# A change to a kernel

A Trainium2 kernel in Tile. Each change is traced through the code before it is run; then its result is given, and at the end why.

## The inputs

From the reference program:

~~~python
D_MODEL = 1024
BATCH = 1
SEQ = 1024
DEPTH = 2
DEC_BATCH = 8
DEC_SEQ = 1
PAST_LEN = 1024
PAGE_SIZE = 128
N_META = 16
HEAD_DIM = 64
ATT_WIDTH = D_MODEL // 2
ATT_HEADS = ATT_WIDTH // HEAD_DIM
ATT_KV_HEADS = ATT_HEADS // 4
KV_WIDTH = ATT_KV_HEADS * HEAD_DIM
WINDOW = 128
ATT_BLOCK = 128
ROPE_THETA = 10000.0
S5_WIDTH = D_MODEL // 4
S5_GROUP_CH = 16
S5_GROUPS = S5_WIDTH // S5_GROUP_CH
S5_STATE = 64
SSD_WIDTH = D_MODEL // 4
SSD_HEAD_DIM = 64
SSD_HEADS = SSD_WIDTH // SSD_HEAD_DIM
SSD_GROUPS = 2
SSD_STATE = 64
SSD_CONV = 4
SSD_CHUNK = 128
SSD_CONV_DIM = SSD_WIDTH + 2 * SSD_GROUPS * SSD_STATE
MIX_WIDTH = ATT_WIDTH + S5_WIDTH + SSD_WIDTH
N_IN = ATT_WIDTH + 2 * KV_WIDTH + S5_WIDTH + SSD_WIDTH + SSD_CONV_DIM + SSD_HEADS
FFN_HIDDEN = ((8 * D_MODEL + 3 * 256 - 1) // (3 * 256)) * 256
NORM_EPS = 1e-6
kernel_name = "hymba_swa_s5_ssd_decoder_step"
F32 = jnp.float32
_first_inputs = setup_inputs
_narrow_inputs = setup_inputs
~~~

The reference program's inputs, by name, type and shape:

~~~text
x_prompt: float32 [1, 1024, 1024]
x_sample: float32 [8, 1, 1024]
cache_k: float32 [2, 8, 128, 2, 64]
cache_v: float32 [2, 8, 128, 2, 64]
state_s5_re: float32 [2, 8, 16, 64]
state_s5_im: float32 [2, 8, 16, 64]
state_ssd_conv: float32 [2, 8, 3, 512]
state_ssd: float32 [2, 8, 4, 64, 64]
meta_tokens: float32 [16, 1024]
ln1_g: float32 [2, 1024]
w_in: float32 [2, 1024, 1796]
attn_sinks: float32 [2, 8]
attn_out_g: float32 [2, 512]
s5_a_re: float32 [2, 16, 64]
s5_a_im: float32 [2, 16, 64]
s5_log_dt: float32 [2, 16]
s5_b_re: float32 [2, 16, 64, 16]
s5_b_im: float32 [2, 16, 64, 16]
s5_c_re: float32 [2, 16, 16, 64]
s5_c_im: float32 [2, 16, 16, 64]
s5_d: float32 [2, 256]
s5_glu_w: float32 [2, 256, 256]
s5_glu_b: float32 [2, 256]
s5_out_g: float32 [2, 256]
ssd_conv_w: float32 [2, 4, 512]
ssd_conv_b: float32 [2, 512]
ssd_dt_bias: float32 [2, 4]
ssd_a_log: float32 [2, 4]
ssd_d: float32 [2, 4]
ssd_norm_g: float32 [2, 256]
w_out: float32 [2, 1024, 1024]
ln2_g: float32 [2, 1024]
w_gate: float32 [2, 1024, 2816]
w_up: float32 [2, 1024, 2816]
w_down: float32 [2, 2816, 1024]
lnf_g: float32 [1024]
~~~

## The kernel

This version passes the check below. Parts that the changes do not touch are left out, as marked.

~~~python
import math
from contextlib import ExitStack
import concourse.bass as bass
import concourse.tile as tile
from concourse import mybir
F32 = mybir.dt.float32
F32R = mybir.dt.float32r
BF16 = mybir.dt.bfloat16
AF = mybir.ActivationFunctionType
ALU = mybir.AluOpType
AX = mybir.AxisListType
PSUM = bass.MemoryType.PSUM
DRAM = bass.MemoryType.DRAM
D = 1024
NMETA = 16
SEQ = 1024
NDEC = 8
NTOK = NMETA + SEQ + NDEC
DEPTH = 2
FH = 2816
NHID = FH // 128
TH = (528, 520)
T0 = (0, 528)
NPR = (528, 512)
CH = (((0, 264), (264, 528)), ((0, 264), (264, 520)))
CHN = (((16, 272), (272, 528)), CH[1])
NK8 = (66, 64)
HGROUPS = ((0, 8), (8, 16), (16, 22))
EPS = 1e-6
MT = ["xs0", "xs1", "B", "C", "dt", "u0", "u1", "k", "v", "q0", "q1", "q2", "q3", "z0", "z1"]
def build(ctx, tc, A):
    nc = tc.nc
    V, S, G, PE = nc.vector, nc.scalar, nc.gpsimd, nc.tensor
    cst = ctx.enter_context(tc.tile_pool(name="cst", bufs=1))
    hlp = ctx.enter_context(tc.tile_pool(name="hlp", bufs=8))
    hhp = ctx.enter_context(tc.tile_pool(name="hhp", bufs=8))
    wp = ctx.enter_context(tc.tile_pool(name="wp", bufs=3))
    stp = ctx.enter_context(tc.tile_pool(name="stp", bufs=3))
    ftp = ctx.enter_context(tc.tile_pool(name="ftp", bufs=2))
    slp = ctx.enter_context(tc.tile_pool(name="slp", bufs=28))
    smp = ctx.enter_context(tc.tile_pool(name="smp", bufs=16))
    kvp = ctx.enter_context(tc.tile_pool(name="kvp", bufs=1))
    big = ctx.enter_context(tc.tile_pool(name="big", bufs=2, space=PSUM))
    mxp = ctx.enter_context(tc.tile_pool(name="mxp", bufs=6, space=PSUM))
    drp = ctx.enter_context(tc.tile_pool(name="drp", bufs=1, space=DRAM))
    uid = [0]
    def nm(s):
        uid[0] += 1
        return f"{s}_{uid[0]}"
    lend = {"from": "s", "half": None, "psum": "o"}
    PSB = {"o": 3, "a": 3}
    def slot():
        if lend["from"] == "hl":
            t = lend["half"]
            if t is not None:
                lend["half"] = None
                return t
            t = hlp.tile([128, 2, 528], F32R, tag="hl", name=nm("hs"))
            lend["half"] = t[:, 1].bitcast(F32)
            return t[:, 0].bitcast(F32)
        return slp.tile([128, 528], F32, tag="s", name=nm("s"))
    def rounded2():
        if lend["from"] == "hl":
            t = hlp.tile([128, 2, 528], F32R, tag="hl", name=nm("hr"))
            return t[:, 0], t[:, 1]
        return [slp.tile([128, 528], F32R, tag="s", name=nm("r")) for _ in range(2)]
    def together(*jobs):
        alive = list(jobs)
        while alive:
            for job in list(alive):
                g, lend["from"], lend["psum"] = job
                if next(g, job) is job:
                    alive.remove(job)
        lend.update({"from": "s", "half": None, "psum": "o"})
    def steps(g, n):
        for _ in range(n):
            next(g, None)
    def one_by_one(*jobs):
        for g in jobs:
            together((g, "s", "o"))
    def small():
        return smp.tile([128, 64], F32, tag="m" + lend["psum"], name=nm("m"), bufs=8)
    def pbig():
        return big.tile([128, 512], F32, tag="b", name=nm("pb"))
    def pmx():
        return mxp.tile([128, 512], F32, tag="x" + lend["psum"], name=nm("px"), bufs=PSB[lend["psum"]])
    def dram(shape, s):
        return drp.tile(shape, F32, tag=nm("d" + s), name=nm("d" + s))
    def const(shape, s, dt=F32):
        return cst.tile(shape, dt, tag=nm("c" + s), name=nm("c" + s))
    def load(out, in_):
        nc.sync.dma_start(out=out, in_=in_)
    evn = [0]
    def evac(out, in_):
        evn[0] += 1
        if evn[0] % 2:
            S.copy(out, in_)
        else:
            V.tensor_copy(out, in_)
# ... lines 100 to 115 left out
    def load_consts():
        load(tri, A["tri"])
        load(kvsel, A["kvsel"])
        load(mask, A["mask"])
    def par(name, l=None):
        o, n = po[name]
        if l is None:
            return pk[:, o:o + n]
        n //= DEPTH
        return pk[:, o + l * n:o + (l + 1) * n]
    x = [None, None]
    def load_x(hf):
        x[hf] = [slp.tile([128, 528], F32, tag="s", name=nm("x")) for k in range(8)]
        for c0, c1 in CH[hf]:
            for k in range(8):
                load(x[hf][k][:, c0:c1], A["xt"][k, :, T0[hf] + c0:T0[hf] + c1])
    def weights(src, nk, parts=1):
        raw = wp.tile([128, 8, 128], F32, tag="wr", name=nm("wr"), bufs=2)
        with tc.high_priority(offset=3000):
            load(raw[:, 0:nk], src)
        wh = wp.tile([128, 8, 128], F32R, tag="wh", name=nm("wh"))
        wl = wp.tile([128, 8, 128], F32R, tag="wl", name=nm("wl"))
        cuts = [nk * i // parts for i in range(parts + 1)]
        for a, b in zip(cuts, cuts[1:]):
            S.copy(wh[:, a:b], raw[:, a:b])
        for a, b in zip(cuts, cuts[1:]):
            V.tensor_sub(wl[:, a:b], raw[:, a:b], wh[:, a:b].bitcast(F32))
        return wh, wl
    def weights_dt(l, mi):
        raw = wp.tile([128, 8, 128], F32, tag="wr", name=nm("wr"), bufs=2)
        with tc.high_priority(offset=3000):
            load(raw, A["w_in"][l, mi])
        wh = wp.tile([128, 8, 128], F32R, tag="wh", name=nm("wh"))
        S.copy(wh, raw)
        wl = wp.tile([128, 8, 128], F32R, tag="wl", name=nm("wl"))
        S.copy(wl, raw)
        V.tensor_sub(wl[:, :, 32:36], raw[:, :, 0:4], wh[:, :, 0:4].bitcast(F32))
        return wh, wl
    def split(dst, cols, src, eng=None):
        h, l = dst[:, 0, cols], dst[:, 1, cols]
        S.copy(h, src)
        (eng or V).tensor_sub(l, src, h.bitcast(F32))
    def mm3(ps, w, acts, c0, c1):
        wh, wl = w
        n = len(acts)
        for k in range(n):
            ah, al = acts[k][:, 0, c0:c1], acts[k][:, 1, c0:c1]
            PE.matmul(ps, wh[:, k, :], ah, start=(k == 0), stop=False)
            PE.matmul(ps, wh[:, k, :], al, start=False, stop=False)
            PE.matmul(ps, wl[:, k, :], ah, start=False, stop=(k == n - 1))
    def rstd_of(tiles, c0, c1, nfeat, scale2, out=None):
        n = c1 - c0
        acc = None
        for t in tiles:
            acc = add_square(acc, t[:, c0:c1], n)
        return rstd_sum(acc, n, scale2 / nfeat, out)
    def add_square(acc, t, n, eng=None):
        sq = ftp.tile([128, 264], F32, tag="sq", name=nm("sq"), bufs=4)
        S.activation(sq[:, :n], t, AF.Square)
        if acc is None:
            return sq
        (eng or G).tensor_tensor(acc[:, :n], acc[:, :n], sq[:, :n], ALU.add)
        return acc
    def rstd_sum(acc, n, scale, out=None):
        rs = ftp.tile([128, 264], F32, tag="rs", name=nm("rs")) if out is None else out
        S.copy(rs[:, :n], rstd_rows(acc, n, scale))
        return rs
    def rstd_diag(acc, n, scale):
        nb = -(-n // 128)
        w = n // nb
        ps = pmx()
        for j in range(nb):
            PE.matmul(ps[0:w, 504 + j:505 + j], acc[:, j * w:j * w + w], ones[:, 0:1], start=True, stop=True)
        sm = small()[0:w, 0:nb]
        S.activation(sm, ps[0:w, 504:504 + nb], AF.Sqrt, bias=epst[0:w, 0:1], scale=scale)
        V.reciprocal(sm, sm)
        dg = ftp.tile([128, 264], F32, tag="dg", name=nm("dg"))
        V.tensor_mul(dg[0:w, :n].rearrange("p (j q) -> p j q", j=nb), ident[0:w, 0:w].unsqueeze(1).to_broadcast([w, nb, w]),
                     sm.unsqueeze(2).to_broadcast([w, nb, w]))
        return w, dg
    def rstd_rows(acc, n, scale):
        w, dg = rstd_diag(acc, n, scale)
        ps = pmx()
        PE.matmul(ps[:, :n], ones[0:w, :], dg[0:w, :n], start=True, stop=True)
        return ps[:, :n]
    def norm_split(tiles, chunks, nfeat, gains, outs):
        for c0, c1 in chunks:
            n = c1 - c0
            rs = rstd_of(tiles, c0, c1, nfeat, 1.0)
            for i, t in enumerate(tiles):
                xn = ftp.tile([128, 264], F32, tag="xn", name=nm("xn"), bufs=4)
                V.scalar_tensor_tensor(xn[:, :n], t[:, c0:c1], gains[:, i:i + 1], rs[:, :n], ALU.mult, ALU.mult)
                split(outs[i], slice(c0, c1), xn[:, :n], G if i % 2 else V)
    def norm_inplace(tiles, chunks, nfeat, gains, scale2=1.0):
        for c0, c1 in chunks:
            n = c1 - c0
            rs = rstd_of(tiles, c0, c1, nfeat, scale2)
            for i, t in enumerate(tiles):
                V.scalar_tensor_tensor(t[:, c0:c1], t[:, c0:c1], gains[:, i:i + 1], rs[:, :n], ALU.mult, ALU.mult)
    def hl():
        return hlp.tile([128, 2, 528], F32R, tag="hl", name=nm("hl"))
    def hh():
        return hhp.tile([128, 2, 528], F32R, tag="hh", name=nm("hh"))
    def chunks_of(l, hf):
        return CH[hf] if l + 1 < DEPTH else CHN[hf]
    P = {}
    for l in range(DEPTH):
        for hf in range(2):
            T = TH[hf]
            for n_ in ("xs0", "xs1", "B", "C", "k", "v", "z0", "z1"):
                P[l, hf, n_] = dram([128, T], n_)
            P[l, hf, "dt"] = dram([4, T], "dt")
            P[l, hf, "u"] = dram([2, 128, 8 * NK8[hf]], "u")
            P[l, hf, "ud"] = dram([2, 128, NDEC], "ud")
            P[l, hf, "q"] = dram([4, 128, T], "q")
            P[l, hf, "mixa"] = dram([4, 128, T], "mixa")
            for j in range(4):
                P[l, hf, f"mix{j}"] = P[l, hf, "mixa"][j]
            for j in range(4, 8):
                P[l, hf, f"mix{j}"] = dram([128, T], "mix")
    def in_norm(l, hf, new):
        xn = [new() for _ in range(8)]
        g = par("ln1", l)
        rs = slot()
        for c0, c1 in CH[hf]:
            acc = None
            for k, t in enumerate(x[hf]):
                h, lo = xn[k][:, 0, c0:c1], xn[k][:, 1, c0:c1]
                S.activation(h, t[:, c0:c1], AF.Copy, scale=g[:, k:k + 1])
                V.scalar_tensor_tensor(lo, t[:, c0:c1], g[:, k:k + 1], h.bitcast(F32), ALU.mult, ALU.subtract)
                acc = add_square(acc, t[:, c0:c1], c1 - c0)
            rstd_sum(acc, c1 - c0, 1.0 / D, rs[:, c0:c1])
        return xn, rs
    def in_proj(l, hf, xr, early=False):
        xn, rs = xr
        bn = [0]
        T = TH[hf]
        nk = NK8[hf]
        for mi, name in enumerate(MT):
            w = weights(A["w_in"][l, mi], 8) if name != "dt" else weights_dt(l, mi)
            st = stp.tile([128, 528], F32, tag="st", name=nm("st"))
            for c0, c1 in CH[hf]:
                n = c1 - c0
                bn[0] += 1
                if early and bn[0] % 2:
                    ps = mxp.tile([128, 512], F32, tag="xa", name=nm("px"), bufs=PSB["a"])
                else:
                    ps = pbig()
                if name == "dt":
                    for k in range(8):
                        PE.matmul(ps[:, :n], w[1][:, k, :], xn[k][:, 0, c0:c1], start=(k == 0), stop=False)
                        PE.matmul(ps[:, :n], w[0][:, k, :], xn[k][:, 1, c0:c1], start=False, stop=(k == 7))
                    S.copy(st[0:4, c0:c1], ps[32:36, :n])
                    V.tensor_add(st[0:4, c0:c1], st[0:4, c0:c1], ps[0:4, :n])
                    V.tensor_mul(st[0:4, c0:c1], st[0:4, c0:c1], rs[0:4, c0:c1])
                    continue
                mm3(ps[:, :n], w, xn, c0, c1)
                if name[0] == "u":
                    e = min(c1, NPR[hf])
                    sv = st[:, 0:8 * nk].rearrange("p (s k) -> p k s", s=8)
                    by8 = lambda t: t.rearrange("p (k s) -> p k s", s=8)
                    V.tensor_mul(sv[:, c0 // 8:e // 8, :], by8(ps[:, :e - c0]), by8(rs[:, c0:e]))
                    if e < c1:
                        V.tensor_mul(st[:, e:c1], ps[:, e - c0:n], rs[:, e:c1])
                else:
                    V.tensor_mul(st[:, c0:c1], ps[:, :n], rs[:, c0:c1])
            with tc.high_priority(offset=3000):
                if name == "dt":
                    load(P[l, hf, "dt"], st[0:4, :T])
                elif name[0] == "u":
                    load(P[l, hf, "u"][int(name[1])], st[:, :8 * nk])
                    if T > 8 * nk:
                        load(P[l, hf, "ud"][int(name[1])], st[:, 8 * nk:T])
                elif name[0] == "q":
                    load(P[l, hf, "q"][int(name[1])], st[:, :T])
                else:
                    load(P[l, hf, name], st[:, :T])
            yield
    S5 = {}
    def s5_prep(l):
# ... lines 296 to 298 left out
        def t8():
            cnt[0] += 1
            return sc[:, cnt[0] - 1, :]
        def mul(a, b, o=None):
            o = t8() if o is None else o
            V.tensor_mul(o, a, b)
            return o
        def add(a, b, o=None):
            o = t8() if o is None else o
            V.tensor_add(o, a, b)
            return o
        def sub(a, b, o=None):
            o = t8() if o is None else o
            V.tensor_sub(o, a, b)
            return o
        def ts(a, s1, s2, o0, o1, o=None):
            o = t8() if o is None else o
            V.tensor_scalar(o, a, s1, s2, o0, o1)
            return o
        def stt(a, s, b, o0, o1, o=None):
            o = t8() if o is None else o
            V.scalar_tensor_tensor(o, a, s, b, o0, o1)
            return o
# ... lines 322 to 331 left out
        c1 = 6.28125
# ... lines 333 to 340 left out
        def horner(cs):
            q = t8()
            V.tensor_scalar_mul(q, z, cs[-1])
            for c in cs[-2::-1]:
                V.scalar_tensor_tensor(q, q, c, z, ALU.add, ALU.mult)
            return q
# ... lines 347 to 349 left out
        sh = stt(qs, 1.0, h, ALU.add, ALU.mult)
        ch = t8()
        V.tensor_scalar_add(ch, qc, 1.0)
        sp = stt(sh, 2.0, ch, ALU.mult, ALU.mult)
        cp = mul(sh, sh)
        V.tensor_scalar(cp, cp, -2.0, 1.0, ALU.mult, ALU.add)
        pw = cst.tile([128, 2, 9, 8], F32, tag=f"pw{l}", name=f"pw{l}")
# ... lines 357 to 363 left out
        def cmul(ar, ai, br, bi, orr, oi):
            mul(ar, br, t1)
            mul(ai, bi, t2)
            sub(t1, t2, orr)
            mul(ar, bi, t1)
            mul(ai, br, t2)
            add(t1, t2, oi)
# ... lines 371 to 384 left out
        V.reciprocal(den, den)
        xr = t8()
        V.tensor_scalar_add(xr, pr[1], -1.0)
        fr, fi = t8(), t8()
        mul(xr, are, t1)
        mul(pi[1], aim, t2)
        add(t1, t2, fr)
        mul(fr, den, fr)
        mul(pi[1], are, t1)
        mul(xr, aim, t2)
        sub(t1, t2, fi)
        mul(fi, den, fi)
# ... lines 397 to 404 left out
        def b16(t):
            return t.unsqueeze(2).to_broadcast([128, 8, 16])
# ... lines 407 to 443 left out
        r8 = cst.tile([128, 8], F32, tag=f"r8{l}", name=f"r8{l}")
# ... lines 445 to 474 left out
        for p in range(0, 8, 2):
# ... lines 476 to 479 left out
            def pb(e, t, n):
                return t[:, e, 0:n, p:p + 2].rearrange("p d a -> p a d")
            def pw_(e):
                return pb(e, pw, 9).unsqueeze(3).to_broadcast([128, 2, 9, 16])
            def cw_(t):
                return t[:, p:p + 2, :].unsqueeze(2).to_broadcast([128, 2, 9, 16])
            def pv_(e):
                return pb(e, rpw, 8).unsqueeze(2).to_broadcast([128, 2, 16, 8])
            def cv_(t):
                return t[:, p:p + 2, :].unsqueeze(3).to_broadcast([128, 2, 16, 8])
# ... lines 490 to 514 left out
            load(dV[p:p + 2].rearrange("a p e n -> p a e n"), vs[:, 0:512].rearrange("p (a e n) -> p a e n", a=2, e=2))
            if pk_ is None:
                pk_ = pmx()
            for a in range(2):
# ... lines 519 to 538 left out
    def s5(l, hf):
        tabs, tabr, dV, dW, dT, pw, r8 = S5[l]
        nk = NK8[hf]
        T = TH[hf]
# ... lines 543 to 548 left out
        if dec:
            s0 = kvp.tile([128, 2, 8, 8], F32, tag="s5st", name=nm("s5st"))
# ... lines 551 to 554 left out
            hn = kvp.tile([128, 2, 8, 8], F32, tag="s5hn", name=nm("s5hn"))
        car = kvp.tile([128, 2, 8], F32, tag=f"s5car{hf}", name=nm("s5car"))
        ys = []
        for r in range(2):
# ... lines 559 to 563 left out
            ut = kvp.tile([128, 8, 80], F32, tag="ut", name=nm("ut"))
# ... lines 565 to 576 left out
            def vmat(p, e, h):
                o = ((p % 2) * 2 + e) * 128 + 64 * h
                return vm[p // 2][:, o:o + 64]
            pre, pim = pmx(), pmx()
            for p in range(4):
                for e, ps in ((0, pre), (1, pim)):
                    for h in range(2):
                        PE.matmul(ps[64 * h:64 * h + 64, p * nu:(p + 1) * nu], vmat(p, e, h), uf[:, 2 * p + h, :],
                                  start=True, stop=True)
            pri = [ps[:, :4 * nu].rearrange("p (a k) -> p a k", a=4) for ps in (pre, pim)]
            prv, piv = [v[:, :, 0:nk] for v in pri]
            C_, S_ = tcv[:, 0, :, 0:nk], tcv[:, 1, :, 0:nk]
# ... lines 589 to 599 left out
            if dec:
                ab = [pw[:, e, 1, 4 * r:4 * r + 4].unsqueeze(2).to_broadcast([128, 4, 8]) for e in range(2)]
                st0 = [s0[:, e, 4 * r:4 * r + 4, :] for e in range(2)]
                q1, q2 = small(), small()
                q1, q2 = q1[:, 0:32].rearrange("p (a b) -> p a b", a=4), q2[:, 0:32].rearrange("p (a b) -> p a b", a=4)
                for e in range(2):
                    G.tensor_tensor(q1, ab[0], st0[e], ALU.mult)
                    G.tensor_tensor(q2, ab[1], st0[1 - e], ALU.mult)
                    G.tensor_tensor(q1, q1, q2, ALU.subtract if e == 0 else ALU.add)
# ... lines 609 to 655 left out
            if dec:
                yt2 = smp.tile([16, 8, 8], F32, tag="yd", name=nm("yd"), bufs=1)
# ... lines 658 to 681 left out
        Y = []
# ... lines 683 to 694 left out
        Z = [slot(), slot()]
# ... lines 696 to 715 left out
    def ssd(l, hf):
        T, NP = TH[hf], NPR[hf]
# ... lines 718 to 722 left out
        if dec:
            cst8 = kvp.tile([128, 4, 8, 3], F32, tag="cst8", name=nm("cst8"))
# ... lines 725 to 765 left out
        sm5 = kvp.tile([128, 9, 20], F32, tag="ssds", name=nm("ssds"), bufs=2)
# ... lines 767 to 830 left out
        for c0, nq, bi in blocks:
# ... lines 832 to 855 left out
            E = slot()
# ... lines 857 to 862 left out
            if hT is not None:
                pce = pmx()
                for r in range(2):
                    for g in range(2):
                        PE.matmul(pce[64 * g:64 * g + 64, r * nq:(r + 1) * nq],
                                  sel3[:, 4 * bi + 2 * g + r:4 * bi + 2 * g + r + 1].to_broadcast([96, 64]),
                                  cs3[:, 0:nq], start=True, stop=True)
                ce = slot()
                cz4 = ce[:, 0:4 * nq].rearrange("p (g r i) -> p g r i", g=2, r=2)
# ... lines 872 to 874 left out
            for t in range(2):
                py = pmx()
                for r in range(2):
                    o_ = py[64 * r:64 * r + 64, 0:nq]
                    PE.matmul(o_, xd_[0:nq, (2 * t + r) * 64:(2 * t + r) * 64 + 64],
                              E[0:nq, (2 * t + r) * nq:(2 * t + r + 1) * nq], start=True, stop=(hT is None))
                    if hT is not None:
                        PE.matmul(o_, hT[:, r, :], cz4[:, t, r, :], start=False, stop=True)
                V.scalar_tensor_tensor(yt[t][:, cols], X[t][:, cols], par("ssdd", l)[:, t:t + 1], py[:, 0:nq],
                                       ALU.mult, ALU.add)
            pst = pmx()
            for g in range(2):
                PE.matmul(pst[64 * g:64 * g + 64, 0:128], btok[:, 64 * g:64 * g + 64],
                          xd_[0:nq, 256 + 128 * g:256 + 128 * g + 128], start=True, stop=True)
            hN = kvp.tile([128, 2, 64], F32, tag="hT", name=nm("hT"), bufs=3)
            if hT is None:
                V.tensor_copy(hN.rearrange("p r d -> p (r d)"), pst[:, 0:128])
            else:
# ... lines 893 to 909 left out
        for t in range(2):
            load(P[l, hf, f"mix{6 + t}"], yt[t][:, :T])
    def ssd_dec(l, X, Bt, Ct, dt, dA, yt):
        NP = NPR[1]
# ... lines 914 to 916 left out
        bc = smp.tile([8, 256], F32, tag="bc", name=nm("bc"), bufs=1)
# ... lines 918 to 927 left out
        for h in range(2):
            for a in range(2):
                PE.matmul(pq[64 * h:64 * h + 64, 16 * a:16 * a + 16], ones[0:8, 0:64],
                          dd[0:8, (a * 2 + h) * 16:(a * 2 + h) * 16 + 16], start=True, stop=True)
        dx = small()
        S.activation(dx[:, 16:32], pq[:, 16:32], AF.Exp)
        for t in range(2):
            V.tensor_mul(dx[:, 8 * t:8 * t + 8], pq[:, 8 * t:8 * t + 8], X[t][:, NP:NP + 8])
        for t in range(2):
            hs, bb, cc = slot(), slot(), slot()
            h3 = hs[:, 0:512].rearrange("p (b n) -> p b n", b=8)
            b3 = bb[:, 0:512].rearrange("p (b n) -> p b n", b=8)
            c3 = cc[:, 0:512].rearrange("p (b n) -> p b n", b=8)
            load(hs[:, 0:512], A["ssdst"][l, t])
            load(b3, db[:, 64 * t:64 * t + 64].unsqueeze(0).to_broadcast([128, 8, 64]))
            load(c3, db[:, 128 + 64 * t:128 + 64 * t + 64].unsqueeze(0).to_broadcast([128, 8, 64]))
            V.tensor_mul(h3, h3, dx[:, 16 + 8 * t:24 + 8 * t].unsqueeze(2).to_broadcast([128, 8, 64]))
            V.tensor_mul(b3, b3, dx[:, 8 * t:8 * t + 8].unsqueeze(2).to_broadcast([128, 8, 64]))
            V.tensor_add(h3, h3, b3)
            load(A["o_ssds"][l, t], hs[:, 0:512])
            V.tensor_mul(c3, c3, h3)
            ysum = small()
# ... lines 950 to 953 left out
    def rows32(dst, src, cols):
        for a in range(2):
            for s in range(2):
                d0, s0 = a * 64 + s * 32, a * 64 + (1 - s) * 32
                yield d0, s0
    def attn(l, hf):
        T, NP = TH[hf], NPR[hf]
# ... lines 961 to 992 left out
        if hf == 0:
            vmeta = kvp.tile([16, 128], F32, tag="vmeta", name=nm("vmeta"))
# ... lines 995 to 997 left out
            kp = kvp.tile([128, 128], F32, tag="kvprev", name=nm("kvprev"))
# ... lines 999 to 1009 left out
        def finish(o_, c0, n):
# ... lines 1011 to 1015 left out
            w, dg = rstd_diag(sq, n, 1.0 / 512)
            def last():
                ps = pmx()
                PE.matmul(ps[:, :n], ones[0:w, :], dg[0:w, :n], start=True, stop=True)
                V.tensor_mul(ov, ov, ps[:, :n].unsqueeze(1).to_broadcast([128, 4, n]))
                load(P[l, hf, "mixa"][:, :, c0:c0 + n].rearrange("j p t -> p j t"), ov)
            ends.append(last)
        def rope(c0, nq):
            qa, qb = slot(), slot()
# ... lines 1025 to 1040 left out
        def geometry(c0, nq, bi):
            if hf == 0 and c0 == 0:
                return 0, 0, 16, 128
            if hf == 0 and bi == 0:
                return 16, 0, 144, 112
            return 128, c0 - 128 + off, 256, 0
        nskv = nsk[:, 0:8].rearrange("p (v j) -> p v j", v=2)
        def scores(blk, qav, jp):
            c0, nq, bi = blk
            nb, k0, nkk, m0 = geometry(*blk)
            sm = small()
            mxx, nmx, den, es, rc = [sm[0:nq, 4 * i:4 * i + 4] for i in range(5)]
# ... lines 1053 to 1055 left out
            for v in range(2):
# ... lines 1057 to 1060 left out
                for j in range(2):
# ... lines 1062 to 1064 left out
                    V.tensor_tensor_reduce(pv[:, j, :], psv[:, j, :], mask[0:nq, m0:m0 + nkk], 1.0, -3.0e38, ALU.add, ALU.max,
                                           mxx[:, 2 * v + j:2 * v + j + 1])
                ps_.append(pv)
            V.scalar_tensor_tensor(v22(nmx), v22(mxx), -0.125, sk, ALU.mult, ALU.min)
            V.tensor_sub(v22(es), v22(nmx), sk)
# ... lines 1070 to 1080 left out
        def values(blk, ps_, jp, po_):
            c0, nq, bi = blk
            nb, k0, nkk, m0 = geometry(*blk)
            pp, pc = [], []
            for kv in range(2):
                pt = pmx()
                for j2 in range(2):
                    pv = ps_[kv][:, j2, :]
                    if nb:
                        PE.transpose(pt[0:nb, j2 * nq:(j2 + 1) * nq], pv[:, 0:nb], ident[0:nq, 0:nq])
                    PE.transpose(pt[0:nq, (2 + j2) * nq:(3 + j2) * nq], pv[:, nb:nb + nq], ident[0:nq, 0:nq])
                pt_ = slot()
                if nb == nq:
                    S.copy(pt_[0:nq, 0:4 * nq], pt[0:nq, 0:4 * nq])
                else:
                    S.copy(pt_[0:nq, 2 * nq:4 * nq], pt[0:nq, 2 * nq:4 * nq])
                    if nb:
                        S.copy(pt_[0:nb, 0:2 * nq], pt[0:nb, 0:2 * nq])
                pp.append(pt_[0:nb, 0:2 * nq])
                pc.append(pt_[0:nq, 2 * nq:4 * nq])
            oo = [po_[64 * kv:64 * kv + 64, 2 * jp * nq:(2 * jp + 2) * nq] for kv in range(2)]
            ld = [slice(64 * kv, 64 * kv + 64) for kv in range(2)]
            if nb:
                vpre = vmeta if nb == 16 else vtok[:, (bi - 1) * 128:bi * 128] if bi > 0 else kvprev[l]
                for kv in range(2):
                    PE.matmul(oo[kv], vpre[:, ld[kv]], pp[kv], start=True, stop=False)
            vcur = vmeta if nb == 0 else vtok[:, bi * 128:bi * 128 + 128]
            for kv in range(2):
                PE.matmul(oo[kv], vcur[:, ld[kv]], pc[kv], start=not nb, stop=True)
            if jp == 1:
                o_ = slot()
                evac(o_[:, 0:4 * nq], po_[:, 0:4 * nq])
                finish(o_, c0, nq)
        todo, ends = [], []
        if dec:
            o8 = slot()
            attn_dec(l, cos, sin, kn[:, 0:8], vt, o8[:, 0:32].rearrange("p (j t) -> p j t", j=4))
            finish(o8, NP, NDEC)
        if l + 1 == DEPTH and hf == 0:
            blocks = blocks[1:]
        nxt = rope(blocks[0][0], blocks[0][1])
        for ib, blk in enumerate(blocks):
            qav = nxt
            po_ = None
            for jp in range(2):
                if jp == 1 and ib + 1 < len(blocks):
                    nxt = rope(blocks[ib + 1][0], blocks[ib + 1][1])
                ps_ = scores(blk, qav, jp)
                if ends:
                    ends.pop(0)()
                if todo:
                    values(*todo.pop(0))
                if po_ is None:
                    po_ = pmx()
                todo.append((blk, ps_, jp, po_))
                yield
        while todo:
            values(*todo.pop(0))
        for f in ends:
            f()
    def attn_dec(l, cos, sin, kn, vt, oT):
        NP = 512
        pq = P[l, 1, "q"]
        qd = smp.tile([128, 2, 4, 8], F32, tag="qd", name=nm("qd"), bufs=1)
# ... lines 1145 to 1156 left out
        ps = pmx()
        for hb in range(2):
            kc = slot()
            load(kc[:, 0:512].rearrange("p (b k) -> p b k", b=4), A["ckt"][l, :, 4 * hb:4 * hb + 4, :])
            for b in range(4):
                PE.matmul(ps[:, (4 * hb + b) * 8:(4 * hb + b) * 8 + 8], kc[:, b * 128:b * 128 + 128],
                          qz[:, (4 * hb + b) * 8:(4 * hb + b) * 8 + 8], start=True, stop=True)
        st_ = small()
        V.tensor_copy(st_, ps[:, 0:64])
# ... lines 1166 to 1169 left out
        PE.transpose(p2[0:64, 0:128], st_, ident)
        PE.matmul(p2[0:64, 128:129], pr_, ones[:, 0:1], start=True, stop=True)
        sm = small()
        mxx, nmx, den, es, rc, nsk = [sm[0:64, i:i + 1] for i in range(6)]
# ... lines 1174 to 1189 left out
        p4 = pmx()
        PE.matmul(p4[:, 0:64], kvsel, dg[0:64, :], start=True, stop=True)
        p5 = pmx()
        for hb in range(2):
            vc = slot()
            load(vc[:, 0:512].rearrange("p (b k) -> p b k", b=4), A["cv"][l, 4 * hb:4 * hb + 4].rearrange("b k d -> k b d"))
            for b in range(4):
                PE.matmul(p5[:, (4 * hb + b) * 8:(4 * hb + b) * 8 + 8], vc[:, b * 128:b * 128 + 128],
                          pT[:, (4 * hb + b) * 8:(4 * hb + b) * 8 + 8], start=True, stop=True)
        on = small()
        onv = on.rearrange("p (b v r) -> p b v r", b=8, v=2)
        vn = vt[:, 512:520].unsqueeze(2).to_broadcast([128, 8, 8])
        V.tensor_mul(on.rearrange("p (b x) -> p b x", b=8), p4[:, 0:64].rearrange("p (b x) -> p b x", b=8), vn)
        p5v = p5[:, 0:64].rearrange("p (b v r) -> p b v r", b=8, v=2)
        for kv in range(2):
            lo, hi = 64 * kv, 64 * kv + 64
            V.tensor_add(oT[lo:hi].rearrange("p r b -> p b r"), p5v[lo:hi, :, kv, :], onv[lo:hi, :, kv, :])
    def mixers(l, hf):
        one_by_one(ssd(l, hf), s5(l, hf))
        together((attn(l, hf), "s", "a"))
    def out_proj(l, hf):
        ch = chunks_of(l, hf)
        a, T = ch[0][0], TH[hf]
        mix = []
        for j in (4, 5, 6, 7, 0, 1, 2, 3):
            st = stp.tile([128, 528], F32, tag="st", name=nm("mo"))
            load(st[:, a:T], P[l, hf, f"mix{j}"][:, a:T])
            m = hl()
            if j < 4:
                h, lo, g = m[:, 0, a:T], m[:, 1, a:T], par("attg", l)[:, j:j + 1]
                S.activation(h, st[:, a:T], AF.Copy, scale=g)
                V.scalar_tensor_tensor(lo, st[:, a:T], g, h.bitcast(F32), ALU.mult, ALU.subtract)
            else:
                split(m, slice(a, T), st[:, a:T])
            mix.append(m)
        for m in range(8):
            w = weights(A["w_out"][l, m], 8)
            for c0, c1 in ch:
                n = c1 - c0
                ps = pbig()
                mm3(ps[:, :n], w, mix, c0, c1)
                V.tensor_add(x[hf][m][:, c0:c1], x[hf][m][:, c0:c1], ps[:, :n])
    def ffn_norm(l, hf):
        xn = [hl() for _ in range(8)]
        norm_split(x[hf], chunks_of(l, hf), D, par("ln2", l), xn)
        return xn
    def ffn_up(l, hf, xn, grp):
        hs = []
        for i in range(*grp):
            wg = weights(A["w_gate"][l, i], 8, 2)
            wu = weights(A["w_up"][l, i], 8, 2)
            ht = hh()
            for c0, c1 in chunks_of(l, hf):
                n = c1 - c0
                pg, pu = pbig(), pbig()
                mm3(pg[:, :n], wg, xn, c0, c1)
                mm3(pu[:, :n], wu, xn, c0, c1)
                with tc.high_priority(offset=3000):
                    th = ftp.tile([128, 264], F32, tag="th", name=nm("th"))
                    S.activation(th[:, :n], pg[:, :n], AF.Tanh, scale=0.5)
                    V.scalar_tensor_tensor(th[:, :n], th[:, :n], 1.0, pg[:, :n], ALU.add, ALU.mult)
                    V.scalar_tensor_tensor(th[:, :n], th[:, :n], 0.5, pu[:, :n], ALU.mult, ALU.mult)
                    split(ht, slice(c0, c1), th[:, :n])
            hs.append(ht)
        return hs
    def ffn_down(l, hf, hs, grp, ms=range(8)):
        g0, g1 = grp
        for m in ms:
            w = weights(A["w_down"][l, m, :, g0:g1, :], g1 - g0)
            for c0, c1 in chunks_of(l, hf):
                n = c1 - c0
                ps = pbig()
                mm3(ps[:, :n], w, hs, c0, c1)
                V.tensor_add(x[hf][m][:, c0:c1], x[hf][m][:, c0:c1], ps[:, :n])
    def ffn(l, hf, xn, between=None):
        for grp in HGROUPS:
            hs = ffn_up(l, hf, xn, grp)
            if between is not None and grp is HGROUPS[-1]:
                ffn_down(l, hf, hs, grp, range(4))
                between()
                ffn_down(l, hf, hs, grp, range(4, 8))
            elif (l, hf) == (DEPTH - 1, 1) and grp is HGROUPS[-1]:
                ffn_end(hs, grp)
            else:
                ffn_down(l, hf, hs, grp)
    def ffn_end(hs, grp):
        g0, g1 = grp
        l, hf = DEPTH - 1, 1
        acc = [None, None]
        for m in range(8):
            w = weights(A["w_down"][l, m, :, g0:g1, :], g1 - g0)
            for i, (c0, c1) in enumerate(CHN[hf]):
                n = c1 - c0
                ps = pbig()
                mm3(ps[:, :n], w, hs, c0, c1)
                t = x[hf][m][:, c0:c1]
                V.tensor_add(t, t, ps[:, :n])
                acc[i] = add_square(acc[i], t, n, V)
                S.activation(t, t, AF.Copy, scale=par("lnf")[:, m:m + 1])
        rs = [rstd_sum(acc[i], c1 - c0, 1.0 / D) for i, (c0, c1) in enumerate(CHN[hf])]
        for i, (c0, c1) in enumerate(CHN[hf]):
            for m in range(8):
                t = x[hf][m][:, c0:c1]
                (G if m % 3 == 2 else V).tensor_tensor(t, t, rs[i][:, :c1 - c0], ALU.mult)
                load(A["o_y"][m, :, T0[hf] + c0:T0[hf] + c1], t)
    def final(hf):
        for c0, c1 in CHN[hf]:
            n = c1 - c0
            final_out(hf, c0, c1, rstd_of(x[hf], c0, c1, D, 1.0))
    def final_out(hf, c0, c1, rs):
        for i in range(8):
            t = x[hf][i][:, c0:c1]
            V.scalar_tensor_tensor(t, t, par("lnf")[:, i:i + 1], rs[:, :c1 - c0], ALU.mult, ALU.mult)
            load(A["o_y"][i, :, T0[hf] + c0:T0[hf] + c1], t)
    load(pk, A["pack"])
    load(ident, A["ident"])
    load_x(0)
    for i in range(0, 96, 32):
        G.tensor_copy(sel3[i:i + 32], ident[i:i + 32, i:i + 32])
    na = in_norm(0, 0, hl)
    load_consts()
    ip, prep = in_proj(0, 0, na, True), s5_prep(0)
    steps(ip, 2)
    load_x(1)
    steps(prep, 3)
    steps(ip, 3)
    sd = ssd(0, 0)
    steps(prep, 3)
    steps(ip, 3)
    nb = in_norm(0, 1, hh)
    steps(prep, 9)
    steps(ip, 9)
    together((s5(0, 0), "s", "o"), (attn(0, 0), "hl", "a"), (sd, "s", "o"))
    one_by_one(in_proj(0, 1, nb))
    load_x(0)
    out_proj(0, 0)
    na = ffn_norm(0, 0)
    mixers(0, 1)
    one_by_one(s5_prep(1))
    ffn(0, 0, na)
    load_x(1)
    out_proj(0, 1)
    na = in_norm(1, 0, hh)
    one_by_one(in_proj(1, 0, na))
    nb = ffn_norm(0, 1)
    mixers(1, 0)
    ffn(0, 1, nb)
    nb = in_norm(1, 1, hh)
    out_proj(1, 0)
    one_by_one(in_proj(1, 1, nb))
    na = ffn_norm(1, 0)
    mixers(1, 1)
    for l in range(DEPTH):
        load(A["o_ko"][l], A["ck"][l, :, 1:128, :])
        load(A["o_vo"][l], A["cv"][l, :, 1:128, :])
    late = []
    def between():
        out_proj(1, 1)
        late.append(ffn_norm(1, 1))
    ffn(1, 0, na, between)
    final(0)
    ffn(1, 1, late[0])
PACK = [("ln1", 16), ("ln2", 16), ("lnf", 8), ("attg", 8), ("s5og", 4), ("ssdg", 4), ("glub", 4), ("s5d", 4),
        ("cw", 32), ("cb", 8), ("dtb", 8), ("alog", 8), ("ssdd", 4), ("sink", 16), ("sinkd", 2),
        ("are", 16), ("aim", 16), ("ldt", 16)]
PACK_OFF = {}
# ... lines 1356 to 1359 left out
NPACK = _o
_OUTS = {
# ... lines 1362 to 1368 left out
def _host(i):
# ... lines 1370 to 1375 left out
    hp = np.concatenate([np.concatenate([np.arange(64 * j, 64 * j + 64), np.arange(64 * (j + 4), 64 * (j + 4) + 64)])
                         for j in range(4)])
    cols = {"k": np.arange(512, 640), "v": np.arange(640, 768), "u0": np.arange(768, 896), "u1": np.arange(896, 1024),
            "z0": np.arange(1024, 1152), "z1": np.arange(1152, 1280), "xs0": np.arange(1280, 1408),
            "xs1": np.arange(1408, 1536), "B": np.arange(1536, 1664), "C": np.arange(1664, 1792),
            "dt": np.arange(1792, 1796)}
    for j in range(4):
        cols[f"q{j}"] = hp[128 * j:128 * j + 128]
    wcols = {n: i["w_in"][:, :, cols[n]] for n in MT}
    wcols["dt"] = np.concatenate([wcols["dt"], np.zeros((2, 1024, 124), f)], axis=2)
    def tiles(w, nm_):
        L, K_, M_ = w.shape
        return c(w.reshape(L, K_ // 128, 128, M_ // 128, 128).transpose(0, 3, 2, 1, 4))
    r["w_in"] = tiles(np.concatenate([wcols[n] for n in MT], axis=2), 0)
    wo = np.concatenate([i["w_out"][:, 512:], i["w_out"][:, hp]], axis=1)
    r["w_out"] = tiles(wo, 0)
    r["w_gate"] = tiles(i["w_gate"], 0)
    r["w_up"] = tiles(i["w_up"], 0)
    r["w_down"] = tiles(i["w_down"], 0)
    r["gluw"] = c(i["s5_glu_w"].reshape(2, 2, 128, 256))
    P = {}
    def feat(a, n):
        return a.reshape(a.shape[0], n, 128).transpose(2, 0, 1)
# ... lines 1399 to 1413 left out
    sd = np.tile(i["attn_sinks"], (1, 16)).T
    P["sinkd"] = sd
    def gn(a):
        a = a.reshape((2, 8, 2, 64) + a.shape[3:])
        a = np.moveaxis(a, (2, 3), (0, 1))
        return a.reshape((128, 2, 8) + a.shape[4:])
# ... lines 1420 to 1450 left out
def kernel(**inputs):
    import numpy as np
    import concourse.bacc as _bacc
    from concourse.bass_utils import run_bass_kernel_spmd as _run
    i = {k: np.asarray(v) for k, v in inputs.items()}
    arrays = _host(i)
    nc = _bacc.Bacc("TRN2", target_bir_lowering=False, num_devices=1)
    A = {}
    for name, a in arrays.items():
        A[name] = nc.dram_tensor(name, a.shape, mybir.dt.from_np(a.dtype), kind="ExternalInput").ap()
    for name, shape in _OUTS.items():
        A[name] = nc.dram_tensor(name, shape, F32, kind="ExternalOutput").ap()
    with tile.TileContext(nc, schedule_with_timeline_sim=True) as tc:
        with ExitStack() as ctx:
            build(ctx, tc, A)
    o = _run(nc, [arrays], core_ids=[0]).results[0]
# ... lines 1467 to 1470 left out
    def kvp_(a):
        return c(a.transpose(0, 2, 1).reshape(2, 1, 128, 2, 64))
    def kvs(old, new):
        new = new.transpose(0, 2, 1)[:, :, None, :]
        return np.concatenate([old, new], axis=2).reshape(2, 8, 128, 2, 64)
    def s5p(a):
        return c(a.reshape(2, 2, 64, 8).transpose(0, 3, 1, 2).reshape(2, 1, 16, 64))
    def s5s(a):
        return c(a.reshape(2, 2, 64, 8, 8).transpose(0, 4, 3, 1, 2).reshape(2, 8, 16, 64))
# ... lines 1480 to 1490 left out
~~~

## The check

Each version is built for the chip and then run in the instruction-level simulator with its race detector on. The run must end, and the outputs must be finite and agree with the reference within bounds. A version can fail by a data race, a semaphore race, a deadlock, NaN or inf, wrong values, a read of memory that it has not written, or a refusal by the build. The simulator fills memory that was never written with NaN and refuses most reads of bytes that still belong to an earlier tile. Tile gives a tile its slot at its first write; tiles of one tag take their slots in the order in which the code first writes them, while other ready work may be reordered; a deadlock over slots is found when the kernel is built.

## Change 1, to the kernel above

~~~diff
--- before.py
+++ after.py
@@ -27,7 +27,7 @@
 NK8 = (66, 64)
 HGROUPS = ((0, 8), (8, 16), (16, 22))
 EPS = 1e-6
-MT = ["xs0", "xs1", "B", "C", "dt", "u0", "u1", "k", "v", "q0", "q1", "q2", "q3", "z0", "z1"]
+MT = 'xs0 xs1 B C dt k v q0 q1 q2 q3 u0 u1 z0 z1'.split()
 def build(ctx, tc, A):
     nc = tc.nc
     V, S, G, PE = nc.vector, nc.scalar, nc.gpsimd, nc.tensor
@@ -50,18 +50,20 @@
     lend = {"from": "s", "half": None, "psum": "o"}
     PSB = {"o": 3, "a": 3}
     def slot():
-        if lend["from"] == "hl":
+        if lend["from"] != "s":
             t = lend["half"]
             if t is not None:
                 lend["half"] = None
                 return t
-            t = hlp.tile([128, 2, 528], F32R, tag="hl", name=nm("hs"))
+            t = lent("hs")
             lend["half"] = t[:, 1].bitcast(F32)
             return t[:, 0].bitcast(F32)
         return slp.tile([128, 528], F32, tag="s", name=nm("s"))
+    def lent(s):
+        return (hlp if lend["from"] == "hl" else hhp).tile([128, 2, 528], F32R, tag=lend["from"], name=nm(s))
     def rounded2():
-        if lend["from"] == "hl":
-            t = hlp.tile([128, 2, 528], F32R, tag="hl", name=nm("hr"))
+        if lend["from"] != "s":
+            t = lent("hr")
             return t[:, 0], t[:, 1]
         return [slp.tile([128, 528], F32R, tag="s", name=nm("r")) for _ in range(2)]
     def together(*jobs):
@@ -72,9 +74,10 @@
                 if next(g, job) is job:
                     alive.remove(job)
         lend.update({"from": "s", "half": None, "psum": "o"})
-    def steps(g, n):
-        for _ in range(n):
-            next(g, None)
+    def step(g, source="s", psum="o"):
+        lend["from"], lend["psum"] = source, psum
+        next(g, None)
+        lend["from"], lend["psum"] = "s", "o"
     def one_by_one(*jobs):
         for g in jobs:
             together((g, "s", "o"))
@@ -155,14 +158,14 @@
         h, l = dst[:, 0, cols], dst[:, 1, cols]
         S.copy(h, src)
         (eng or V).tensor_sub(l, src, h.bitcast(F32))
-    def mm3(ps, w, acts, c0, c1):
+    def mm3(ps, w, acts, c0, c1, order=None):
         wh, wl = w
-        n = len(acts)
-        for k in range(n):
+        order = order or range(len(acts))
+        for k in order:
             ah, al = acts[k][:, 0, c0:c1], acts[k][:, 1, c0:c1]
-            PE.matmul(ps, wh[:, k, :], ah, start=(k == 0), stop=False)
+            PE.matmul(ps, wh[:, k, :], ah, start=(k == order[0]), stop=False)
             PE.matmul(ps, wh[:, k, :], al, start=False, stop=False)
-            PE.matmul(ps, wl[:, k, :], ah, start=False, stop=(k == n - 1))
+            PE.matmul(ps, wl[:, k, :], ah, start=False, stop=(k == order[-1]))
     def rstd_of(tiles, c0, c1, nfeat, scale2, out=None):
         n = c1 - c0
         acc = None
@@ -246,7 +249,7 @@
                 acc = add_square(acc, t[:, c0:c1], c1 - c0)
             rstd_sum(acc, c1 - c0, 1.0 / D, rs[:, c0:c1])
         return xn, rs
-    def in_proj(l, hf, xr, early=False):
+    def in_proj(l, hf, xr, early=0):
         xn, rs = xr
         bn = [0]
         T = TH[hf]
@@ -257,7 +260,7 @@
             for c0, c1 in CH[hf]:
                 n = c1 - c0
                 bn[0] += 1
-                if early and bn[0] % 2:
+                if mi < early and bn[0] % 2:
                     ps = mxp.tile([128, 512], F32, tag="xa", name=nm("px"), bufs=PSB["a"])
                 else:
                     ps = pbig()
@@ -1207,11 +1210,12 @@
     def mixers(l, hf):
         one_by_one(ssd(l, hf), s5(l, hf))
         together((attn(l, hf), "s", "a"))
-    def out_proj(l, hf):
+    def out_proj(l, hf, seq=range(8), banks=None):
         ch = chunks_of(l, hf)
         a, T = ch[0][0], TH[hf]
-        mix = []
-        for j in (4, 5, 6, 7, 0, 1, 2, 3):
+        mix, bn = [None] * 8, [0]
+        for i in seq:
+            j = (4, 5, 6, 7, 0, 1, 2, 3)[i]
             st = stp.tile([128, 528], F32, tag="st", name=nm("mo"))
             load(st[:, a:T], P[l, hf, f"mix{j}"][:, a:T])
             m = hl()
@@ -1221,13 +1225,15 @@
                 V.scalar_tensor_tensor(lo, st[:, a:T], g, h.bitcast(F32), ALU.mult, ALU.subtract)
             else:
                 split(m, slice(a, T), st[:, a:T])
-            mix.append(m)
+            mix[i] = m
         for m in range(8):
             w = weights(A["w_out"][l, m], 8)
             for c0, c1 in ch:
                 n = c1 - c0
-                ps = pbig()
-                mm3(ps[:, :n], w, mix, c0, c1)
+                tag = banks[bn[0] % len(banks)] if banks else "b"
+                bn[0] += 1
+                ps = pbig() if tag == "b" else mxp.tile([128, 512], F32, tag="x" + tag, name=nm("px"), bufs=PSB[tag])
+                mm3(ps[:, :n], w, mix, c0, c1, list(seq))
                 V.tensor_add(x[hf][m][:, c0:c1], x[hf][m][:, c0:c1], ps[:, :n])
     def ffn_norm(l, hf):
         xn = [hl() for _ in range(8)]
@@ -1308,21 +1314,19 @@
         G.tensor_copy(sel3[i:i + 32], ident[i:i + 32, i:i + 32])
     na = in_norm(0, 0, hl)
     load_consts()
-    ip, prep = in_proj(0, 0, na, True), s5_prep(0)
-    steps(ip, 2)
-    load_x(1)
-    steps(prep, 3)
-    steps(ip, 3)
-    sd = ssd(0, 0)
-    steps(prep, 3)
-    steps(ip, 3)
-    nb = in_norm(0, 1, hh)
-    steps(prep, 9)
-    steps(ip, 9)
-    together((s5(0, 0), "s", "o"), (attn(0, 0), "hl", "a"), (sd, "s", "o"))
+    ip, prep, at, sd = in_proj(0, 0, na, 6), s5_prep(0), attn(0, 0), ssd(0, 0)
+    todo = dict(i=(ip,), p=(prep,), a=(at, "hh", "a"), d=(sd,))
+    for c in "iixpppiiiipppppppppppppppaiaiaiaiaiaiaiaiaiiii":
+        if c == "x":
+            load_x(1)
+        else:
+            step(*todo[c])
+    nb = in_norm(0, 1, hl)
+    sv = s5(0, 0)
+    together((sv, "s", "o"), (at, "hh", "a"), (sd, "s", "o"))
     one_by_one(in_proj(0, 1, nb))
     load_x(0)
-    out_proj(0, 0)
+    out_proj(0, 0, (0, 1, 4, 5, 6, 7, 2, 3), "bao")
     na = ffn_norm(0, 0)
     mixers(0, 1)
     one_by_one(s5_prep(1))
~~~

### Trace

1. Hunks in order.
 - `MT` is reordered: k, v, q0-q3 now come before u0, u1. It touches `w_in` indices and the order in which the `P` DRAM tiles are written.
 - `slot`, `lent`, `rounded2`: any lender other than "s" is accepted; "hh" draws on `hhp` (8 slots, tag "hh").
 - `steps` becomes `step`, which sets `lend["from"]` and `lend["psum"]` for one `next`.
 - `mm3` gets `order`, which moves the start and stop flags.
 - `in_proj`: `early` becomes a count, and bank tag "xa" is used only for `mi < early`.
 - `out_proj`: `seq` and `banks`; `mix[i]` is filled by index; tags b, xa, xo.
 - Top level: the string schedule starts `attn(0,0)` between in_proj steps, lent from "hh"; `nb` moves from `hh` to `hl`; `out_proj(0,0)` gets a sequence and banks.

2. `MT`. The split string gives xs0 xs1 B C dt k v q0 q1 q2 q3 u0 u1 z0 z1, which is 15 names, the same set as before. The host builds `r["w_in"]` from `np.concatenate([wcols[n] for n in MT], axis=2)` and the device indexes `A["w_in"][l, mi]` through `enumerate(MT)`. Both follow one list, and dt stays at index 4 with its padding to 128 columns. The branches for dt, u and q test the name, not the index. Consistent.

3. `mm3`. Default callers pass no order, so `order` is `range(8)` or `range(6)`, and `order[0]`, `order[-1]` work on a range. For `out_proj(0,0)` the list is [0,1,4,5,6,7,2,3]. The start flag falls on the first matmul issued for k=0 and the stop flag on the `wl` matmul of k=3, the last issued. The flag that clears written-bits is therefore on the first matmul of the group, as the Trainium skill's PSUM page requires. Each group owns its bank, since each `ps` is a whole 2 KiB tile.

4. `mix`. With i=0, j=4; i=4, j=0; i=2, j=6. `mix[i]` holds tile j for weight rows k=i, which is the pairing `append` gave. All eight indices are filled before the matmuls. The default `range(8)` gives the old order.

5. `banks="bao"`. Trips: bn 0 is b, 1 is xa, 2 is xo, 3 is b, and so on to the sixteenth tile, bn 15, which is b. `PSB` has keys "a" and "o" with 3 each, so tags xa and xo keep their bufs, and PSUM remains 2+3+3 = 8 banks. Each tile is read once by `V.tensor_add` and then freed. The shape is [128,512] fp32 with n at most 264. VectorE takes one PSUM input and one SBUF input, which is legal.

6. Count of the string: "ii", x, "ppp", "iiii", 15 p, then nine "ai" pairs, then "iii". So i = 2+4+9+3 = 18, p = 18, a = 9. in_proj has 15 yields, so all of z1 is stored by the fifteenth i; the others find the end, and `next(g, None)` tolerates that. Prep had 3+3+9 = 15 steps before and now has 18, so `S5[0]` is set at least as far as before when `s5(0, 0)` starts. `ssd` is only started inside `together`, after every `P` store.

7. Does a half left by an `a` step leak into another job? `step` does not clear `lend["half"]`. An `i` step runs with "s", where `slot()` goes directly to `slp` and never looks at `half`. The next `a` step takes the half again, still an hh half. `in_norm(0,1,hl)` calls `slot()` with "s". In `together` only `at` uses "hh". The closing `lend.update` clears it. No cross-pool leak.

8. Slots of "hl" and "hh". `na` holds 8 hl tiles until in_proj(0,0) has issued its last matmul, which is before `nb = in_norm(0, 1, hl)` in code. `nb` then reuses them, and `out_proj(0,0)` reuses them after in_proj(0,1). No hl tile of a later user is needed by an earlier one. "hh" has no other user in this phase; the next is `in_norm(1, 0, hh)`. attn had 8 hl tiles before and now has 8 hh tiles of equal shape, so its own demand sees the same capacity.

9. PSUM tag "xa". in_proj uses it for mi 0 to 5, and the first `a` comes after exactly six i. Afterwards in_proj uses only "b" and attn has all three xa banks. Each early tile is released by its multiply in the same step (in the dt branch, by `V.tensor_add`). No xa tile stays held.

10. Pool "s", 28 slots. During prep, x[1] takes 8 and `rs` of hf 0 takes 1, with x[0] released by in_norm(0,0). That leaves 19 for `s5_prep(0)`, and x[1] is now released only by the later `in_norm(0,1)`. Could prep need more? `one_by_one(s5_prep(1))` runs later with the 8 live x[0] tiles, so it fits into 20. Here it has 19. Prep's peak is in left-out lines, and the printed part shows only a pairwise loop with transient tables, so a peak of exactly 20 is possible but unlikely.

11. Tags shared across the new interleaving. In_proj uses `wr`, `wh`, `wl`, `st`, "b" and no `ftp`. `in_norm(0,1)` uses "sq", "rs", "dg" while attn may hold one "dg" in `ends`. "dg" has 2 slots, and the reader `last` uses an "xa" bank and waits for nothing in `in_norm`. The scheduler may run it ahead, so no circle forms.

12. Reads of `P` by attn. The stores so far at a1 are xs0, xs1, B, C, dt, k; a2 also has v; a3 q0; a4 q1; a5 q2; a6 q3. Is anything read earlier? k is present at a1. `v` is read for `vmeta`/`vtok`, and the q tiles in `rope`, whose qa and qb cover 4·nq columns each, so all four q. `nxt = rope(...)` precedes the loop's first `yield`. A read of q before a6, or of v at a1, would touch unwritten DRAM. The preparation lines of attn are left out, and so are any yields among them. If five or more yields precede `rope`, at least one of them before the load of v, every read follows its store in code and Tile orders it by the DRAM tile dependence; with fewer, a read touches unwritten DRAM.

13. The fit bears on step 12. The first `a` follows the step that stores k, the next follows v, and a6 follows q3. That matches a preparation split into steps for k and then v. The printed lines neither confirm nor refute it, so it stays the chief risk.

14. `ssd`, `s5` and attn output stores are all issued by the end of `together`, and `out_proj(0,0)` reads the mix tiles after them. `seq` puts the ssd tiles (j = 6, 7) last, which affects waiting and the order in which the matmuls of a group are added.

15. Weighing. The index, flag, bank, lending and slot changes all close. The riskiest new access is attn's early read of `P[0,0,"v"]` and the q tiles; its closing line is not printed, and only the alignment of the string with `MT` supports it. Second is the 19-slot margin in prep. The forecast is a pass, with a read of unwritten DRAM as the likeliest failure.

Verdict before the run: it passes the check (chance of passing: 68 in 100).

### Result

The version produced NaN or inf.

~~~text
NonfiniteError: dv_36_110 has 67584 nan elements, 100%
~~~

## Trying a fix

Step 12 found this: `dv_36_110` is `P[0,0,"v"]`, whose 128 × 528 words are the 67584 NaN elements. The first `a` follows six `i`, one before the v store. Attention must start after q3, the eleventh `i`, because `rope` needs every q tile too.

~~~diff
--- before.py
+++ after.py
@@ -1317,5 +1317,5 @@
     ip, prep, at, sd = in_proj(0, 0, na, 6), s5_prep(0), attn(0, 0), ssd(0, 0)
     todo = dict(i=(ip,), p=(prep,), a=(at, "hh", "a"), d=(sd,))
-    for c in "iixpppiiiipppppppppppppppaiaiaiaiaiaiaiaiaiiii":
+    for c in "iixpppiiiipppppppppppppppiiiiiaiaiaiaiaaaaa":
         if c == "x":
             load_x(1)
~~~

Eleven `i` now store k, v and q0 to q3 before attention is touched; four more alternate with it and finish z1. Attention still gets nine steps and prep eighteen, so the state at `in_norm(0, 1, hl)` should match the failing version, which did build. The remaining risk is slot order with attention's denser run, or a numerical or race fault hidden behind the NaN. A pass is likely. Chance of passing: 85 in 100.

The patched version passed the check.

The run confirms that starting attention after eleven `i` steps passes the check; the patched version was not run on a chip. The patch cures the fault. It gives up the overlap of attention with the steps of v and q0 to q3, and keeps that with u0, u1, z0 and z1. That `rope` "needs every q tile too" rests on left-out load lines, and no run tested where between v and q3 attention may first start.

## Why change 1 failed

Tile derives a dependence from the accesses traced so far. A load traced ahead of its store does not wait for it, so it reads the simulator's NaN fill.

The original kernel kept this order by its schedule alone: `steps(ip, ...)` summed to 17 for 15 names before attention began.

A chip would be harmed too: by the code's order the load takes whatever HBM held (not run).

The trace in hindsight. Step 12 found the right place and listed the stores correctly. It then supposed that attention might yield often enough beforehand, and step 13 took the fit between the string and `MT` as support.

The printed code leans the other way. `nxt = rope(blocks[0][0], blocks[0][1])` and `scores(blk, qav, jp)` both precede the only printed `yield` of `attn`. The failing run settles it for v: the store of v stands between the first and the second "a", so a load of v that found nothing written belongs to the first step. The original schedule, where attention started only after the whole projection, gave it no need for earlier yields. A string that looks tailored is no evidence of a yield.

The read of unwritten DRAM that steps 12 and 15 named as a risk is what happened; the run reported it through the NaN that was read. Step 15 repeated the forecast on the same unsupported alignment. The counts of 18 "i" steps and nine "a" steps hold for the failing version.

Two side statements are false without bearing on the result. Step 8 names `in_norm(1, 0, hh)` as the next user of "hh", but `ffn(0, 0, na)` comes before it and `ffn_up` calls `hh()`. Step 11 lists the tag "rs" for `in_norm(0,1)`, but `in_norm` passes `rs[:, c0:c1]` as `out` to `rstd_sum`, so no tile of that tag is made there.

The patched version moves the first "a" behind the store of q3, so it needs no yield in the left-out preparation.

To carry over. When generators are re-interleaved in Tile, follow each one from `yield` to `yield` and list every DRAM tile that each stretch loads. Each load must come after its store in the order in which the code is traced, because a later store cannot supply an earlier load.
